# A change to a kernel

A Trainium2 kernel in Tile for eight cores. Each change is traced through the code before it is run; then its result is given, and at the end why.

## The inputs

From the reference program:

~~~python
D_MODEL = 1024
BATCH = 1
SEQ = 2048
DEPTH = 1
MIX_WIDTH = D_MODEL
HEAD_DIM = 64
RWKV_WIDTH = MIX_WIDTH // 2
ATTN_WIDTH = MIX_WIDTH - RWKV_WIDTH
RWKV_HEADS = RWKV_WIDTH // HEAD_DIM
ATTN_HEADS = ATTN_WIDTH // HEAD_DIM
DECAY_LORA = 64
AAA_LORA = 64
GATE_LORA = 128
DILATED_PAIRS = ((128, 1), (512, 4), (2048, 16))
ATTN_BLOCK = 128
D_FF = -(-8 * D_MODEL // (3 * 256)) * 256
NORM_EPS = 1e-6
GN_EPS = 64e-5
RWKV_SHIFT_COLS = 3 * RWKV_WIDTH + DECAY_LORA + AAA_LORA + GATE_LORA
IN_COLS = RWKV_SHIFT_COLS + 3 * ATTN_WIDTH
kernel_name = 'hybrid_rwkv7_dilated_attn'
_first_inputs = setup_float32
_narrow_inputs = setup_float32
~~~

The reference program's inputs, by name, type and shape, before any split over the cores:

~~~text
x: bfloat16 [1, 2048, 1024]
mix_norm_g: bfloat16 [1, 1024]
w_in: bfloat16 [1, 1024, 3328]
mu_shift: bfloat16 [1, 1792]
decay_w0: bfloat16 [1, 512]
decay_w2: bfloat16 [1, 64, 512]
iclr_a0: bfloat16 [1, 512]
iclr_a2: bfloat16 [1, 64, 512]
gate_g2: bfloat16 [1, 128, 512]
k_k: bfloat16 [1, 512]
k_a: bfloat16 [1, 512]
r_k: bfloat16 [1, 8, 64]
ln_x_w: bfloat16 [1, 512]
ln_x_b: bfloat16 [1, 512]
attn_out_g: bfloat16 [1, 512]
w_out: bfloat16 [1, 1024, 1024]
ffn_norm_g: bfloat16 [1, 1024]
w_gate: bfloat16 [1, 1024, 2816]
w_up: bfloat16 [1, 1024, 2816]
w_down: bfloat16 [1, 2816, 1024]
final_norm_g: bfloat16 [1024]
~~~

## The kernel

This version passes the check below.

~~~python
import concourse.bass as bass
import concourse.tile as tile
from concourse import mybir
from concourse.kernels.custom_comms.mesh import (
    tile_mesh_allgather_device,
    tile_mesh_alltoall_device,
)
FP = mybir.dt.float32
BF = mybir.dt.bfloat16
ACT = mybir.ActivationFunctionType
ALU = mybir.AluOpType
AX = mybir.AxisListType
P = 128
SEQ = 2048
D = 1024
DFF = 2816
NF = DFF // P
NT = SEQ // P
GROUPS = [list(range(8))]
DECAY_C = 0.6065306597126334
NEG = -1.0e30
NPRE = 3
def input_shard_spec():
    eight = ("core_a", "core_b", "hbm")
    return {
        "decay_w0": (None, eight),
        "decay_w2": (None, None, eight),
        "iclr_a0": (None, eight),
        "iclr_a2": (None, None, eight),
        "gate_g2": (None, None, eight),
        "k_k": (None, eight),
        "k_a": (None, eight),
        "r_k": (None, eight, None),
        "ln_x_w": (None, eight),
        "ln_x_b": (None, eight),
        "attn_out_g": (None, eight),
    }
def kernel(tc, ins, outs):
    nc = tc.nc
    out = outs[0]
    dump = globals().get("DUMP") or (lambda *a: None)
    V, S, G, T = nc.vector, nc.scalar, nc.gpsimd, nc.tensor
    pid = nc.sync.partition_id()
    def act(o, i, f, **kw):
        return S.activation(o, i, f, **kw)
    with tc.sbuf_pool(name="keep", bufs=1) as keep:
        def bank(shape=(P, 512), dt=FP, tag="p"):
            return psp.tile(list(shape), dt, tag=tag, bufs=banks[tag], name=tag)
        ident = keep.tile([P, P], BF, name="ident")
        G.memset(ident[:], 1.0)
        G.affine_select(ident[:], ident[:], [[1, P]], ALU.is_equal, 0.0, base=0, channel_multiplier=-1)
        eps6 = keep.tile([P, 1], FP, name="eps6")
        G.memset(eps6[:], 1e-6)
        epsg = keep.tile([P, 1], FP, name="epsg")
        G.memset(epsg[:], 64e-5)
        usc = keep.tile([P, 1], FP, name="usc")
        G.memset(usc[:], 0.125)
        G.memset(usc[64:65, :], 1e-3)
        mhalf = keep.tile([P, 8], FP, name="mhalf")
        G.memset(mhalf[:], -0.5)
        ycat = keep.tile([P, SEQ], BF, name="ycat")
        xo = keep.tile([P, 2, D], BF, name="xo")
        rc = keep.tile([P, 8, 256], BF, name="rc")
        wt_cm = tc.sbuf_pool(name="wts", bufs=1, side="right")
        wts = wt_cm.__enter__()
        wgs = [wts.tile([P, 8, 256], BF, name=f"wg{i}") for i in range(NPRE)]
        wus = [wts.tile([P, 8, 256], BF, name=f"wu{i}") for i in range(NPRE)]
        mid_cm = tc.sbuf_pool(name="mid", bufs=1)
        mid = mid_cm.__enter__()
        mid2_cm = tc.sbuf_pool(name="mid2", bufs=1, side="right")
        mid2 = mid2_cm.__enter__()
        rkT = mid2.tile([P, SEQ], BF, name="rkT")
        vvT = mid2.tile([P, SEQ], BF, name="vvT")
        qT = mid.tile([P, SEQ], BF, name="qT")
        kT = mid.tile([P, SEQ], BF, name="kT")
        lx = mid.tile([P, 2, SEQ], BF, name="lx")
        lor, xg = lx[:, 0, :], lx[:, 1, :]
        bh = mid.tile([P, NT, 2, 64], BF, name="bh")
        kh = mid.tile([P, NT, 2, 64], BF, name="kh")
        qy = mid.tile([P, SEQ], BF, name="qy")
        Sst = mid.tile([P, 2 * NT + 1, 64], BF, name="Sst")
        chunk_ind = mid.tile([P, 2], BF, name="chunk_ind")
        va = [mid.tile([P, NT, 65], BF, name=f"va{i}") for i in range(3)]
        S32 = [mid.tile([64, 64], FP, name=f"S32{i}") for i in range(2)]
        PmB = [[mid.tile([P, 4, P], BF, name=f"PmB{g}{l}") for l in range(5)] for g in range(2)]
        X0 = [mid.tile([P, 4, P], BF, name=f"X0{g}") for g in range(2)]
        bm4 = mid.tile([P, 4], BF, name="bm4")
        e32 = mid.tile([P, 32], BF, name="e32")
        Cv = mid.tile([P, 192], BF, name="Cv")
        Ck = mid.tile([P, 192], BF, name="Ck")
        banks = {"p": 8}
        ps_cm = tc.psum_pool(name="psa", bufs=1)
        psp = ps_cm.__enter__()
        col = lambda ap: ap.rearrange("o c -> c o")
        prm = keep
        with tc.sbuf_pool(name="pa", bufs=1) as pa:
            xin = ins["x"]
            wi = ins["w_in"]
            for m in range(2):
                nc.sync.dma_start(xo[:, m, :], xin[0, bass.ds(pid * 256 + m * P, P), :])
            first = pa.tile([P, 8], BF, name="first")
            V.memset(first[:], 1.0)
            V.memset(first[:, 0:1], 0.0)
            xp = pa.tile([P, 8], BF, name="xp")
            nc.sync.dma_start(xp[:], xin[0, bass.ds((pid * 256 + 2047) % 2048, 1), :].rearrange("o (k p) -> p (o k)", p=P))
            pmask = pa.tile([P, 1], BF, name="pmask")
            nc.sync.dma_start(pmask[:], first[:, bass.ds(pid, 1)])
            g_mix = prm.tile([P, 8], BF, name="g_mix")
            nc.sync.dma_start(g_mix[:], ins["mix_norm_g"][0, :].rearrange("(k p) -> p k", p=P))
            w_in = pa.tile([P, 8, 640], BF, name="w_in")
            def load_w(dst, ncol, off):
                nc.sync.dma_start(
                    w_in[:, :, dst : dst + ncol],
                    wi[0, :, bass.ds(off, ncol)].rearrange("(k p) c -> p k c", p=P),
                )
            nc.sync.dma_start(w_in[:, :, 384:640], wi[0, :, 1536:1792].rearrange("(k p) c -> p k c", p=P))
            mu_b = prm.tile([P, 4], BF, name="mu_b")
            V.memset(mu_b[:], 0.0)
            mu = ins["mu_shift"]
            nc.sync.dma_start(mu_b[:, 2:3], col(mu[0:1, 1536:1664]))
            nc.sync.dma_start(mu_b[:, 3:4], col(mu[0:1, 1664:1792]))
            for dst, off in ((256, 1792), (320, 2304), (0, 0), (64, 512), (128, 1024), (192, 2816)):
                load_w(dst, 64, pid * 64 + off)
            nc.sync.dma_start(mu_b[0:64, 0:1], col(mu[0:1, bass.ds(pid * 64, 64)]))
            nc.sync.dma_start(mu_b[64:128, 0:1], col(mu[0:1, bass.ds(pid * 64 + 512, 64)]))
            nc.sync.dma_start(mu_b[0:64, 1:2], col(mu[0:1, bass.ds(pid * 64 + 1024, 64)]))
            bd = prm.tile([P, P], BF, name="bd")
            V.memset(bd[:], 0.0)
            nc.sync.dma_start(bd[0:64, 0:64], ins["decay_w2"][0])
            nc.sync.dma_start(bd[64:128, 64:128], ins["iclr_a2"][0])
            g2 = prm.tile([P, 64], BF, name="g2")
            nc.sync.dma_start(g2[:], ins["gate_g2"][0])
            brow = prm.tile([P, 4, 2, 64], BF, name="brow")
            V.memset(brow[:], 0.0)
            nc.sync.dma_start(brow[0:1, :, 0, :], ins["decay_w0"][0:1, :].unsqueeze(1).to_broadcast([1, 4, 64]))
            nc.sync.dma_start(brow[0:1, :, 1, :], ins["iclr_a0"][0:1, :].unsqueeze(1).to_broadcast([1, 4, 64]))
            hp = prm.tile([P, 5, 64], BF, name="hp")
            nc.sync.dma_start(hp[:, 0, :], ins["k_k"][0, :].partition_broadcast(P))
            nc.sync.dma_start(hp[:, 1, :], ins["k_a"][0, :].partition_broadcast(P))
            nc.sync.dma_start(hp[:, 2, :], ins["r_k"][0, 0, :].partition_broadcast(P))
            nc.sync.dma_start(hp[:, 3, :], ins["ln_x_w"][0, :].partition_broadcast(P))
            nc.sync.dma_start(hp[:, 4, :], ins["ln_x_b"][0, :].partition_broadcast(P))
            lnw = prm.tile([P, 4], BF, name="lnw")
            nc.sync.dma_start(lnw[0:64, 2:3], col(ins["attn_out_g"][0:1, :]))
            V.memset(lnw[0:64, 3:4], 0.0)
            nc.sync.dma_start(lnw[64:128, 3:4], col(ins["k_k"][0:1, :]))
            g_ffn = prm.tile([P, 8], BF, name="g_ffn")
            nc.sync.dma_start(g_ffn[:], ins["ffn_norm_g"][0, :].rearrange("(k p) -> p k", p=P))
            gfin = prm.tile([P, D], BF, name="gfin")
            nc.sync.dma_start(gfin[:], ins["final_norm_g"][:].partition_broadcast(P))
            hTo = pa.tile([P, 8, 257], BF, name="hTo")
            hT = pa.tile([P, 8, SEQ], BF, name="hT")
            ssq = pa.tile([P, 4], FP, name="ssq")
            rst = pa.tile([P, 3], FP, name="rst")
            junk = pa.tile([P, 3, D], BF, name="junk")
            gmf = prm.tile([P, 8], FP, name="gmf")
            ones_f = pa.tile([P, P], FP, name="ones_f")
            man_cm = tc.manual_schedule(engines={mybir.EngineType.Pool, mybir.EngineType.DVE, mybir.EngineType.Activation})
            man_cm.__enter__()
            V.memset(ones_f[:], 1.0)
            V.memset(qT[64:128, :], 0.0)
            V.memset(kT[64:128, :], 1.0)
            V.memset(ssq[:], 1.0)
            act(junk[:, 2, 0:1], eps6[:], ACT.Square)
            m_incl = keep.tile([P, P], BF, name="m_incl")
            m_str = keep.tile([P, P], BF, name="m_str")
            m_suf = keep.tile([P, P], BF, name="m_suf")
            for t, op, cm, st in ((m_incl, ALU.is_ge, -1, 1), (m_str, ALU.is_gt, -1, 1), (m_suf, ALU.is_gt, 1, -1)):
                G.memset(t[:], 0.0)
                for q in range(2):
                    sub = t[64 * q : 64 * q + 64, 64 * q : 64 * q + 64]
                    G.memset(sub, 1.0)
                    G.affine_select(sub, sub, [[st, 64]], op, 0.0, base=0, channel_multiplier=cm)
            mask4 = keep.tile([P, 4, P], BF, name="mask4")
            for q, m in enumerate((m_str, m_incl, m_str, m_incl)):
                G.tensor_copy(mask4[:, q, :], m[:])
            V.scalar_tensor_tensor(junk[:, 2, 8:16], xp[:], 1.0, xp[:], ALU.mult, ALU.mult, accum_out=ssq[:, 3:4])
            act(junk[:, 0, :], xo[:, 0, :], ACT.Square, accum_out=ssq[:, 0:1])
            V.scalar_tensor_tensor(junk[:, 1, :], xo[:, 1, :], 1.0, xo[:, 1, :], ALU.mult, ALU.mult, accum_out=ssq[:, 1:2])
            pss = bank([P, 1])
            T.matmul(pss[:], ones_f[:], ssq[:, 3:4], start=True, stop=True)
            V.tensor_copy(ssq[:, 2:3], pss[:])
            V.tensor_scalar(rst[:], ssq[:, 0:3], 1.0 / D, 1e-6, ALU.mult, ALU.add)
            G.tensor_tensor(rst[:], rst[:], mhalf[:, 0:3], ALU.pow)
            dgs = []
            for m in range(2):
                dg = pa.tile([P, P], BF, name=f"dg{m}")
                V.tensor_scalar(dg[:], ident[:], rst[:, m : m + 1], None, ALU.mult)
                dgs.append(dg)
            V.tensor_copy(gmf[:], g_mix[:])
            cc_cm = tc.collective(replica_groups=GROUPS, shared_outs=[hT[:], lx[:]], sems=5)
            cc = cc_cm.__enter__()
            recv = cc.sems
            for d2 in range(4):
                pt = bank([P, 2, 256])
                for d in range(2):
                    for m in range(2):
                        T.matmul(pt[:, d, m * P : (m + 1) * P], xo[:, m, (2 * d2 + d) * P : (2 * d2 + d + 1) * P], dgs[m][:], start=(d == 0 and m == 0), stop=(d == 1 and m == 1), skip_group_check=True)
                for d in range(2):
                    q = 2 * d2 + d
                    if d:
                        act(hTo[:, q, 1:257], pt[:, d, :], ACT.Copy, scale=gmf[:, q : q + 1])
                    else:
                        V.tensor_scalar(hTo[:, q, 1:257], pt[:, d, :], gmf[:, q : q + 1], None, ALU.mult)
                cc.remote_dma_broadcast_einops(hT[:, 2 * d2 : 2 * d2 + 2, :], hTo[:, 2 * d2 : 2 * d2 + 2, 1:257], remote_sem=recv[d2], repeat="R p d t -> S p d (R t)")
            rp = pa.tile([P, 1], FP, name="rp")
            V.tensor_tensor(rp[:], rst[:, 2:3], pmask[:], ALU.mult)
            V.scalar_tensor_tensor(hTo[:, :, 0], xp[:], rp[:], gmf[:], ALU.mult, ALU.mult)
            lvl = {}
            for b in (1, 2, 4, 8, 16, 32):
                m = keep.tile([P, P], BF, name=f"lvl{b}")
                lvl[b] = m
                nb = P // (2 * b)
                G.memset(m[:], 0.0)
                v = m[:].rearrange("p (n two b) -> p n two b", two=2, b=b)[:, :, 0, :]
                G.memset(v, 1.0)
                G.affine_select(v, v, [[-2 * b, nb], [0, b]], ALU.is_ge, 0.0, base=-b, channel_multiplier=1)
                G.affine_select(v, v, [[2 * b, nb], [0, b]], ALU.is_ge, 0.0, base=2 * b - 1, channel_multiplier=-1)
            lvl1t = keep.tile([P, P], BF, name="lvl1t")
            G.memset(lvl1t[:], 0.0)
            v = lvl1t[:].rearrange("p (n two) -> p n two", two=2)[:, :, 1]
            G.memset(v, 1.0)
            G.affine_select(v, v, [[2, P // 2]], ALU.is_equal, 0.0, base=0, channel_multiplier=-1)
            mb_q = keep.tile([P, 3, P], BF, name="mb_q")
            G.memset(mb_q[:], 0.0)
            G.affine_select(mb_q[:, 0, :], mb_q[:, 0, :], [[1, P]], ALU.is_ge, NEG, base=0, channel_multiplier=-1)
            for q in (1, 2):
                G.affine_select(mb_q[:, q, :], mb_q[:, q, :], [[-1, P]], ALU.is_ge, NEG, base=0, channel_multiplier=1)
            mb_k = keep.tile([P, 2, P], BF, name="mb_k")
            G.memset(mb_k[:], 0.0)
            G.affine_select(mb_k[:, 0, :], mb_k[:, 0, :], [[-1, P]], ALU.is_ge, NEG, base=0, channel_multiplier=1)
            G.affine_select(mb_k[:, 1, :], mb_k[:, 1, :], [[1, P]], ALU.is_ge, NEG, base=0, channel_multiplier=-1)
            ones_b = keep.tile([P, P], BF, name="ones_b")
            G.memset(ones_b[:], 1.0)
            inv64 = keep.tile([P, 64], BF, name="inv64")
            G.memset(inv64[:], 1.0 / 64)
            row0 = keep.tile([P, P], BF, name="row0")
            G.memset(row0[:], 0.0)
            G.memset(row0[0:1, :], 1.0)
            G.memset(bm4[:], 1.0)
            G.affine_select(bm4[:], bm4[:], [[-32, 4]], ALU.is_ge, 0.0, base=0, channel_multiplier=1)
            G.affine_select(bm4[:], bm4[:], [[32, 4]], ALU.is_ge, 0.0, base=31, channel_multiplier=-1)
            V.tensor_copy(e32[:], ident[:, 0:32])
            for q in range(1, 4):
                V.tensor_tensor(e32[:], e32[:], ident[:, 32 * q : 32 * q + 32], ALU.add)
            V.tensor_copy(Cv[:, 0:128], ident[:])
            V.memset(Cv[0:64, 128:192], -1.0 / 64)
            V.memset(Cv[64:128, 128:192], 0.0)
            V.tensor_tensor(Cv[:, 128:192], Cv[:, 128:192], ident[:, 0:64], ALU.add)
            V.tensor_copy(Ck[:, 0:128], ident[:])
            V.memset(chunk_ind[:], 0.0)
            V.memset(chunk_ind[0:64, 0:1], 1.0)
            V.memset(chunk_ind[64:128, 1:2], 1.0)
            for i in range(3):
                V.memset(va[i][:, :, 64:65], 1.0)
            V.memset(Sst[0:64, 0, :], 0.0)
            V.memset(S32[0][:], 0.0)
            mu_f = prm.tile([P, 4], FP, name="mu_f")
            mu1 = prm.tile([P, 4], FP, name="mu1")
            V.tensor_copy(mu_f[:, 2:4], mu_b[:, 2:4])
            V.tensor_scalar(mu1[:, 2:4], mu_b[:, 2:4], -1.0, 1.0, ALU.mult, ALU.add)
            lo = pa.tile([P, 2, 256], BF, name="lo")
            for q in range(2):
                pl = bank([P, 257])
                for k in range(8):
                    T.matmul(pl[:], w_in[:, k, 384 + q * P : 512 + q * P], hTo[:, k, :], start=(k == 0), stop=(k == 7))
                tmp = pa.tile([P, 512], FP, tag="tmp", bufs=3, name="tmp")
                act(tmp[:, 0:256], pl[:, 1:257], ACT.Copy, scale=mu1[:, 2 + q : 3 + q])
                V.scalar_tensor_tensor(lo[:, q, :], pl[:, 0:256], mu_f[:, 2 + q : 3 + q], tmp[:, 0:256], ALU.mult, ALU.add)
            act(lo[0:64, 0, :], lo[0:64, 0, :], ACT.Tanh)
            act(lo[:, 1, :], lo[:, 1, :], ACT.Sigmoid)
            cc.remote_dma_broadcast_einops(lx[:], lo[:], remote_sem=recv[4], repeat="R p q t -> S p q (R t)")
            for d2 in range(4):
                cc.wait_inc(recv[d2], 16, acquire=[hT[:, 2 * d2 : 2 * d2 + 2, :]])
            cc.wait_inc(recv[4], 16, acquire=[lx[:]])
            cc_cm.__exit__(None, None, None)
            def after(t):
                G.memset(t, 0.0)
            for i in range(NPRE):
                after(wgs[i][:, 0, 0:1])
                after(wus[i][:, 0, 0:1])
            G.memset(bh[:], 0.0)
            G.memset(kh[:], 0.0)
            G.memset(qy[64:128, :], 0.0)
            G.memset(Sst[64:128], 0.0)
            for t in (X0[0], X0[1], *PmB[0], *PmB[1]):
                G.tensor_copy(t[:], ident[:].unsqueeze(1).to_broadcast([P, 4, P]))
            man_cm.__exit__(None, None, None)
            def load_gu(t, name, i):
                nc.sync.dma_start(t[:], ins[name][0, :, i * 256 : (i + 1) * 256].rearrange("(k p) f -> p k f", p=P))
            for i in range(NPRE):
                load_gu(wgs[i], "w_gate", i)
                load_gu(wus[i], "w_up", i)
            V.tensor_copy(mu_f[:, 0:2], mu_b[:, 0:2])
            V.tensor_scalar(mu1[:, 0:2], mu_b[:, 0:2], -1.0, 1.0, ALU.mult, ALU.add)
            lnf = prm.tile([P, 4], FP, name="lnf")
            V.tensor_copy(lnf[0:64, 2:3], lnw[0:64, 2:3])
            V.tensor_copy(lnf[:, 3:4], lnw[:, 3:4])
            V.tensor_scalar(Ck[:, 128:192], ident[:, 64:128], lnf[:, 3:4], None, ALU.mult)
            gff = prm.tile([P, 8], FP, name="gff")
            V.tensor_copy(gff[:], g_ffn[:])
            last = pa.tile([P, 2], FP, name="last")
            V.memset(last[:], 0.0)
            order = [(2, g) for g in range(4)] + [(0, g) for g in range(4)] + [(1, g) for g in range(4)]
            pps = {}
            def proj(c, lo_, hi_):
                cg, g = c
                if c not in pps:
                    pps[c] = bank()
                for k in range(lo_, hi_):
                    T.matmul(pps[c][:], w_in[:, k, cg * P : (cg + 1) * P], hT[:, k, 512 * g : 512 * g + 512], start=(k == 0), stop=(k == 7))
            for d2 in range(3):
                for c in order[:7]:
                    proj(c, 2 * d2, 2 * d2 + 2)
            for n, c in enumerate(order):
                proj(c, 6 if n < 7 else 0, 8)
                pp = pps[c]
                cg, g = c
                ts = slice(512 * g, 512 * g + 512)
                if cg == 2:
                    act(qT[0:64, ts], pp[0:64, :], ACT.Copy, scale=0.125)
                    V.tensor_copy(kT[0:64, ts], pp[64:128, :])
                    continue
                dst = (rkT, vvT)[cg]
                tmp = pa.tile([P, 512], FP, tag="tmp", bufs=3, name="tmp")
                act(tmp[:], pp[:], ACT.Copy, scale=mu1[:, cg : cg + 1])
                V.scalar_tensor_tensor(dst[:, 512 * g + 1 : 512 * g + 512], pp[:, 0:511], mu_f[:, cg : cg + 1], tmp[:, 1:512], ALU.mult, ALU.add)
                V.scalar_tensor_tensor(dst[:, 512 * g : 512 * g + 1], last[:, cg : cg + 1], mu_f[:, cg : cg + 1], tmp[:, 0:1], ALU.mult, ALU.add)
                V.tensor_copy(last[:, cg : cg + 1], pp[:, 511:512])
            dump("rkT", rkT[:]); dump("vvT", vvT[:]); dump("qT", qT[:]); dump("kT", kT[:]); dump("lx", lx[:])
        ps_cm.__exit__(None, None, None)
        banks = {"p": 4, "a": 3, "c": 1}
        ps_cm = tc.psum_pool(name="psb", bufs=1, reuse_waits="tile")
        psp = ps_cm.__enter__()
        def drive(*streams):
            live = [[s, w, 0.0] for s, w in streams]
            while live:
                cur = min(live, key=lambda e: e[2])
                try:
                    next(cur[0])
                    cur[2] += 1.0 / cur[1]
                except StopIteration:
                    live.remove(cur)
        def run(*gens):
            for gen in gens:
                yield from gen
        def weave(*gens):
            live = list(gens)
            while live:
                for gen in list(live):
                    try:
                        next(gen)
                    except StopIteration:
                        live.remove(gen)
                    else:
                        yield
        with tc.sbuf_pool(name="pb", bufs=1, reuse_waits="tile") as pb:
            pel_cm = tc.sbuf_pool(name="pelt", bufs=1, side="right", reuse_waits="tile")
            pel = pel_cm.__enter__()
            rk = pel.tile([P, NT, 192], BF, name="rk")
            sga = pel.tile([P, NT, P], BF, name="sga")
            vt = pel.tile([P, NT, 64], BF, name="vt")
            bk4 = pb.tile([P, NT, 3, 64], BF, name="bk4")
            av = pb.tile([P, NT, 2, 64], BF, name="av")
            bv = pb.tile([P, NT, 64], BF, name="bv")
            vc = pb.tile([P, NT, 64], BF, name="vc")
            pC = pb.tile([64, 2 * NT], FP, name="pC")
            negm = pb.tile([P, 3, NT], BF, name="negm")
            v4 = vvT[:].rearrange("p (n i r) -> p n r i", n=4, r=4)
            v16 = vvT[:].rearrange("p (i r) -> p r i", r=16)
            def bc(ap, n):
                return ap.unsqueeze(2).to_broadcast([P, n, 64])
            def hb(i, n):
                return hp[:, i, :].unsqueeze(1).to_broadcast([P, n, 64])
            def s_gates():
                for q in range(4):
                    pz = bank()
                    T.matmul(pz[:], row0[:], brow[:].rearrange("p a b c -> p (a b c)"), start=True, stop=False, skip_group_check=True)
                    for j in range(4):
                        t = 4 * q + j
                        T.matmul(pz[:, j * P : (j + 1) * P], lor[:, t * P : (t + 1) * P], bd[:], start=False, stop=(j == 3), skip_group_check=True)
                    act(sga[:, 4 * q : 4 * q + 4, :], pz[:].rearrange("p (a b) -> p a b", a=4), ACT.Sigmoid)
                    yield
                pc = bank([64, 2 * NT], FP)
                for t in range(NT):
                    T.matmul(pc[:, 2 * t : 2 * t + 2], sga[:, t, 0:64], chunk_ind[:], start=(t == 0), stop=(t == NT - 1), skip_group_check=True)
                act(pC[:], pc[:], ACT.Exp, scale=-DECAY_C)
                yield
            def s_vbr():
                for br in (1, 2):
                    for h in range(2):
                        pv = bank([P, 8, P], BF, tag="a")
                        for j in range(8):
                            c = 8 * h + j
                            src = v4[:, c // 4, c % 4, :] if br == 1 else v16[:, c, :]
                            T.transpose(pv[:, j, :], src, ident[:])
                        act(va[br][:, 8 * h : 8 * h + 8, 0:64], pv[:, :, 64:128], ACT.Copy)
                        yield
            ksq = pel.tile([P, 2, NT], FP, name="ksq")
            def s_rk():
                for h in range(4):
                    hs = slice(4 * h, 4 * h + 4)
                    sc = pel.tile([P, 4, 64], BF, tag="sc", bufs=2, name="sc")
                    for u in range(2):
                        us = slice(4 * h + 2 * u, 4 * h + 2 * u + 2)
                        pr = bank([P, 2, 192])
                        for j in range(2):
                            t = 4 * h + 2 * u + j
                            T.matmul(pr[:, j, :], rkT[:, t * P : (t + 1) * P], Ck[:], start=(j == 0), stop=(j == 1), skip_group_check=True)
                        act(rk[:, us, :], pr[:], ACT.Copy)
                        act(sc[:, 2 * u : 2 * u + 2], pr[:, :, 128:192], ACT.Square)
                    V.reduce_sum(ksq[:, 0, hs], sc[:], AX.X)
                    if h % 2:
                        h2 = slice(4 * h - 4, 4 * h + 4)
                        V.tensor_scalar_max(ksq[:, 1, h2], ksq[:, 0, h2], 1e-24)
                        G.tensor_tensor(ksq[:, 1, h2], ksq[:, 1, h2], mhalf[:], ALU.pow)
                    yield
            def s_prep(h):
                H = 4
                hs = slice(H * h, H * h + H)
                for u in range(2):
                    us = slice(H * h + 2 * u, H * h + 2 * u + 2)
                    pr = bank([P, 2, 192])
                    for j in range(2):
                        t = H * h + 2 * u + j
                        T.matmul(pr[:, j, :], vvT[:, t * P : (t + 1) * P], Cv[:], start=(j == 0), stop=(j == 1), skip_group_check=True)
                    act(vt[:, us, :], pr[:, :, 0:64], ACT.Copy)
                    act(va[0][:, us, 0:64], pr[:, :, 64:128], ACT.Copy)
                    act(vc[:, us, :], pr[:, :, 128:192], ACT.Copy)
                yield
                def tl(nm, dt=BF, w=64):
                    return pel.tile([P, H, w] if w else [P, 4, H], dt, tag=nm, bufs=2, name=nm)
                et = [tl(f"e{i}") for i in range(4)]
                kn, kp, bn, sc2 = tl("kn"), tl("kp"), tl("bn"), tl("sc2")
                st = tl("st", FP, 0)
                r3 = lambda a: a.rearrange("p (a b) -> p a b", a=H)
                r_ = rk[:, hs, 0:64]
                k_ = rk[:, hs, 64:128]
                a_ = sga[:, hs, 64:128]
                pi = bank()
                T.matmul(pi[:, 0:256], m_incl[:], sga[:, hs, 0:64], start=True, stop=True)
                T.matmul(pi[:, 256:512], m_str[:], sga[:, hs, 0:64], start=True, stop=True)
                act(et[2][:], r3(pi[:, 0:256]), ACT.Exp, scale=DECAY_C)
                act(et[1][:], r3(pi[:, 256:512]), ACT.Exp, scale=-DECAY_C)
                act(et[0][:], r3(pi[:, 0:256]), ACT.Exp, scale=-DECAY_C)
                yield
                V.scalar_tensor_tensor(kp[:], a_, 1.0, hb(1, H), ALU.subtract, ALU.mult)
                V.scalar_tensor_tensor(kp[:], kp[:], 1.0, k_, ALU.add, ALU.mult)
                V.tensor_mul(bk4[:, hs, 1, :], kp[:], et[2][:])
                V.tensor_mul(bk4[:, hs, 2, :], r_, et[0][:])
                yield
                V.tensor_mul(kn[:], rk[:, hs, 128:192], bc(ksq[:, 1, hs], H))
                V.tensor_mul(av[:, hs, 0, :], kn[:], et[1][:])
                V.scalar_tensor_tensor(bn[:], kn[:], -1.0, a_, ALU.mult, ALU.mult)
                V.tensor_mul(bk4[:, hs, 0, :], bn[:], et[2][:])
                yield
                pf = bank()
                T.matmul(pf[:, 0:256], m_suf[:], sga[:, hs, 0:64], start=True, stop=True)
                act(et[3][:], r3(pf[:, 0:256]), ACT.Exp, scale=-DECAY_C)
                for q in range(2):
                    ps_ = slice(64 * q, 64 * q + 64)
                    G.tensor_mul(bh[ps_, hs, q, :], bn[ps_], et[3][ps_])
                for q in range(2):
                    ps_ = slice(64 * q, 64 * q + 64)
                    G.tensor_mul(kh[ps_, hs, q, :], kp[ps_], et[3][ps_])
                yield
                G.tensor_mul(sc2[:], r_, kp[:])
                G.tensor_mul(sc2[:], sc2[:], hb(2, H))
                V.reduce_sum(st[:, 2, :], sc2[:], AX.X)
                V.tensor_mul(bv[:, hs], vt[:, hs], bc(st[:, 2, :], H))
                G.tensor_tensor(bv[:, hs], bv[:, hs], hb(4, H), ALU.add)
                yield
            q1 = qT[:].rearrange("p (c i) -> p c i", i=P)
            q4 = qT[:].rearrange("p (i r) -> p r i", r=4)
            q16 = qT[:].rearrange("p (i r) -> p r i", r=16)
            k1 = kT[:].rearrange("p (o i) -> p o i", o=1)
            k4 = kT[:].rearrange("p (i r) -> p r i", r=4)
            k16 = kT[:].rearrange("p (i r) -> p r i", r=16)
            def s_max():
                for br in range(2):
                    for c2 in range(8):
                        pS = bank([P, 2, 256], tag="a")
                        for j in range(2):
                            c = 2 * c2 + j
                            if br == 0:
                                n, r, qv, kv = c, 0, q1[:, c, :], k1
                            else:
                                n, r, kv = c // 4, c % 4, k4
                                qv = q4[:, r, n * P : (n + 1) * P]
                            if n == 0:
                                for hf in range(2):
                                    T.matmul(pS[:, j, hf * P : (hf + 1) * P], ident[:], mb_q[:, 1, :], start=(j == 0 and hf == 0), stop=False, skip_group_check=True)
                                    T.matmul(pS[:, j, hf * P : (hf + 1) * P], qv, kv[:, r, 0:P], start=False, stop=True, skip_group_check=True)
                            else:
                                T.matmul(pS[:, j, :], ident[:], mb_q[:, 0:2, :].rearrange("p a b -> p (a b)"), start=(j == 0), stop=False, skip_group_check=True)
                                T.matmul(pS[:, j, :], qv, kv[:, r, (n - 1) * P : (n + 1) * P], start=False, stop=True, skip_group_check=True)
                        V.tensor_reduce(negm[:, br, 2 * c2 : 2 * c2 + 2], pS[:], AX.X, ALU.max, negate=True)
                        yield
                for c4 in range(4):
                    pS = bank([P, 4, P], tag="a")
                    for j in range(4):
                        r = 4 * c4 + j
                        T.matmul(pS[:, j, :], ident[:], mb_q[:, 1, :], start=(j == 0), stop=False, skip_group_check=True)
                        T.matmul(pS[:, j, :], q16[:, r, :], k16[:, r, :], start=False, stop=True, skip_group_check=True)
                    V.tensor_reduce(negm[:, 2, 4 * c4 : 4 * c4 + 4], pS[:], AX.X, ALU.max, negate=True)
                    yield
            def s_rows():
                dm = pb.tile([P, NT, 4], BF, name="dm")
                V.tensor_tensor(dm[:], negm[:, 2, :].unsqueeze(2).to_broadcast([P, NT, 4]), bm4[:].unsqueeze(1).to_broadcast([P, NT, 4]), ALU.mult)
                p2 = bank([4, 512], tag="a")
                for r in range(16):
                    T.matmul(p2[:].rearrange("p (i r) -> p r i", r=16)[:, r, :], dm[:, r, :], e32[:], start=(r == 0), stop=(r == 15), skip_group_check=True)
                row4 = pb.tile([4, 512], BF, name="row4")
                act(row4[:], p2[:], ACT.Copy)
                yield
                p0 = bank([4, 4, P], tag="a")
                p1 = bank([4, 512], tag="a")
                for j in range(4):
                    T.matmul(p0[:, j, :], negm[:, 0, :].rearrange("p (g j) -> p j g", j=4)[:, j, :], ident[:], start=(j == 0), stop=(j == 3), skip_group_check=True)
                    T.matmul(p1[:].rearrange("p (i r) -> p r i", r=4)[:, j, :], negm[:, 1, :].rearrange("p (g j) -> p j g", j=4)[:, j, :], ident[:], start=(j == 0), stop=(j == 3), skip_group_check=True)
                V.tensor_tensor(row4[:], p0[:].rearrange("p a b -> p (a b)"), row4[:], ALU.min)
                V.tensor_tensor(row4[:], p1[:], row4[:], ALU.min)
                nc.sync.dma_start(qT[64:65, :], row4[:])
                yield
            at = pb
            def s_exp():
                pe3 = []
                for c4 in range(4):
                    pS = bank([P, 4, P], tag="a")
                    T.matmul(pS[:], ident[:], mb_k[:, 1, :].unsqueeze(1).to_broadcast([P, 4, P]), start=True, stop=False, skip_group_check=True)
                    for j in range(4):
                        r = 4 * c4 + j
                        T.matmul(pS[:, j, :], k16[:, r, :], q16[:, r, :], start=False, stop=(j == 3), skip_group_check=True)
                    pe = at.tile([P, 4, P], BF, name=f"pe3{c4}")
                    act(pe[:], pS[:], ACT.Exp)
                    pe3.append(pe)
                    yield
                for g in range(4):
                    pu = bank([65, 512], tag="a")
                    u4 = pu[:].rearrange("p (i r) -> p r i", r=4)
                    u16 = pu[:].rearrange("p (i r) -> p r i", r=16)
                    first = True
                    for br in range(2):
                        for prev in range(2):
                            if prev and br and g == 0:
                                continue
                            pS = bank([P, 4, P], tag="a")
                            lo = 1 if (prev and br == 0 and g == 0) else 0
                            T.matmul(pS[:], ident[:], mb_k[:, 0 if prev else 1, :].unsqueeze(1).to_broadcast([P, 4, P]), start=True, stop=False, skip_group_check=True)
                            for j in range(lo, 4):
                                if br == 0:
                                    qv, kv = q1[:, 4 * g + j, :], k1[:, 0, (4 * g + j - prev) * P : (4 * g + j - prev + 1) * P]
                                else:
                                    qv = q4[:, j, g * P : (g + 1) * P]
                                    kv = k4[:, j, (g - prev) * P : (g - prev + 1) * P]
                                T.matmul(pS[:, j, :], kv, qv, start=False, stop=(j == 3), skip_group_check=True)
                            pe = at.tile([P, 4, P], BF, tag="pe", bufs=3, name="pe")
                            act(pe[:, lo:, :], pS[:, lo:, :], ACT.Exp)
                            yield
                            for j in range(lo, 4):
                                vb = va[br][:, (4 * g + j - prev) if br == 0 else 4 * (g - prev) + j, :]
                                dst = pu[:, j * P : (j + 1) * P] if br == 0 else u4[:, j, :]
                                T.matmul(dst, vb, pe[:, j, :], start=first, stop=False, skip_group_check=True)
                                first = False
                    for r in range(16):
                        T.matmul(u16[:, r, :], va[2][:, r, :], pe3[r // 4][:, r % 4, 32 * g : 32 * g + 32], start=False, stop=(r == 15), skip_group_check=True)
                    uT = at.tile([65, 512], FP, tag="uT", bufs=2, name="uT")
                    act(uT[:], pu[:], ACT.Copy)
                    yield
                    ts = slice(512 * g, 512 * g + 512)
                    sq = at.tile([65, 512], BF, tag="sq", bufs=2, name="sq")
                    act(sq[:], uT[:], ACT.Square, scale=usc[0:65, :])
                    pq = bank([P, 4], tag="a")
                    for j in range(4):
                        T.matmul(pq[:, j : j + 1], sq[:, j * P : (j + 1) * P], ones_b[0:65, 0:1], start=(j == 0), stop=(j == 3), skip_group_check=True)
                    rn = at.tile([P, 4], FP, tag="rn", bufs=2, name="rn")
                    V.tensor_copy(rn[:], pq[:])
                    rb = at.tile([P, 4], BF, tag="rb", bufs=2, name="rb")
                    G.tensor_tensor(rb[:], rn[:], mhalf[:, 0:4], ALU.pow)
                    yield
                    prs = bank([64, 4, P], tag="a")
                    for j in range(4):
                        T.matmul(prs[:, j, :], rb[:, j : j + 1].to_broadcast([P, 64]), ident[:], start=(j == 0), stop=(j == 3), skip_group_check=True)
                    V.scalar_tensor_tensor(ycat[64:128, ts], uT[0:64, :], lnf[0:64, 2:3], prs[:].rearrange("p a b -> p (a b)"), ALU.mult, ALU.mult)
                    yield
            lb = lambda m: m[:].unsqueeze(1).to_broadcast([P, 4, P])
            lbi = lambda m: m[:].bitcast(mybir.dt.uint16).unsqueeze(1).to_broadcast([P, 4, P])
            tts, Ts, Xs, Ys, WUs, Mts = {}, {}, {}, {}, {}, {}
            def s_mat(g):
                tg = pb.tile([P, 4, 4, P], BF, tag="tg", bufs=4, name="tg")
                pT = bank([P, 4, P])
                for j in range(4):
                    t = 4 * g + j
                    pt = bank([64, 4, P], BF)
                    T.transpose(pt[:, 0, :], av[:, t, 0, :], ident[:])
                    for q in range(3):
                        T.transpose(pt[:, [2, 3, 1][q], :], bk4[:, t, q, :], ident[:])
                    cl = pb.tile([64, 4, P], BF, tag="cl", bufs=3, name="cl")
                    act(cl[:], pt[:], ACT.Copy)
                    yield
                    pM = bank([P, 4, P])
                    ar = cl[:, 0:2, :].rearrange("p a b -> p (a b)")
                    T.matmul(pM[:, 0:2, :], cl[:, 2, :], ar, start=True, stop=False, skip_group_check=True)
                    T.matmul(pM[:, 2:4, :], cl[:, 3, :], ar, start=False, stop=True, skip_group_check=True)
                    T.matmul(pT[:, j, :], cl[:, 0, :], cl[:, 2, :], start=(j == 0), stop=(j == 3), skip_group_check=True)
                    tt = tg[:, j]
                    tts[t] = tt
                    V.tensor_tensor(tt[:, 0::2, :], pM[:, 0::2, :], mask4[:, 0::2, :], ALU.mult)
                    act(tt[:, 1::2, :], pM[:, 1::2, :], ACT.Copy)
                    G.tensor_tensor(tt[:, 1::2, :], tt[:, 1::2, :], mask4[:, 1::2, :], ALU.mult)
                    yield
                V.copy_predicated(X0[g % 2][:], lbi(lvl[1]), pT[:])
                pA = bank([P, 4, 64])
                for j in range(4):
                    t = 4 * g + j
                    T.matmul(pA[:, j, :], tts[t][:, 2, :], vc[:, t, :], start=(j == 0), stop=(j == 3), skip_group_check=True)
                act(av[:, 4 * g : 4 * g + 4, 1, :], pA[:], ACT.Copy)
                Y = pb.tile([P, 4, P], BF, tag=f"Y{g % 2}", bufs=2, name="Y")
                V.tensor_tensor(Y[:], tg[:, :, 0, :], lb(lvl1t), ALU.mult)
                V.tensor_tensor(Y[:], Y[:], lb(ident), ALU.add)
                Xs[g], Ys[g] = X0[g % 2], Y
                yield
            def s_inv(g):
                X, Y = Xs[g], Ys[g]
                for l, b in enumerate((2, 4, 8, 16, 32)):
                    pP = bank([P, 4, P])
                    for j in range(4):
                        T.matmul(pP[:, j, :], tts[4 * g + j][:, 0, :], X[:, j, :], start=(j == 0), stop=(j == 3), skip_group_check=True)
                    Pm = PmB[g % 2][l]
                    V.copy_predicated(Pm[:], lbi(lvl[b]), pP[:])
                    yield
                    pY = bank([P, 4, P])
                    for j in range(4):
                        T.matmul(pY[:, j, :], Pm[:, j, :], Y[:, j, :], start=(j == 0), stop=(j == 3), skip_group_check=True)
                    if b != 32:
                        pX = bank([P, 4, P])
                        Xn = pb.tile([P, 4, P], BF, tag=f"X{g % 2}", bufs=2, name="Xn")
                        for j in range(4):
                            T.matmul(pX[:, j, :], Y[:, j, :], Pm[:, j, :], start=(j == 0), stop=(j == 3), skip_group_check=True)
                        if g % 2:
                            act(Xn[:], pX[:], ACT.Copy)
                        else:
                            V.tensor_copy(Xn[:], pX[:])
                    Yn = pb.tile([P, 4, P], BF, tag=f"Y{g % 2}", bufs=2, name="Yn")
                    act(Yn[:], pY[:], ACT.Copy)
                    X, Y = Xn, Yn
                    yield
                pW = bank([P, 4, P])
                for j in range(4):
                    T.matmul(pW[:, j, :], Y[:, j, :], av[:, 4 * g + j].rearrange("p a b -> p (a b)"), start=(j == 0), stop=(j == 3), skip_group_check=True)
                WU = pb.tile([P, 4, P], BF, tag="WU", bufs=4, name="WU")
                act(WU[:], pW[:], ACT.Copy)
                WUs[g] = WU
                yield
                pMt = bank([P, 4, P])
                for j in range(4):
                    T.matmul(pMt[:, j, :], WU[:, j, :], bh[:, 4 * g + j].rearrange("p a b -> p (a b)"), start=(j == 0), stop=(j == 3), skip_group_check=True)
                Mt = pb.tile([P, 4, P], BF, tag="Mt", bufs=4, name="Mt")
                act(Mt[:], pMt[:], ACT.Copy)
                Mts[g] = Mt
                yield
                pQ = bank([64, 4, P])
                for j in range(4):
                    t = 4 * g + j
                    T.matmul(pQ[:, j, :], WU[:, j, 0:64], tts[t][:, 1, :], start=(j == 0), stop=False, skip_group_check=True)
                    T.matmul(pQ[:, j, :], bk4[:, t, 2, :], ident[:], start=False, stop=(j == 3), skip_group_check=True)
                act(qy[0:64, 512 * g : 512 * g + 512], pQ[:].rearrange("p a b -> p (a b)"), ACT.Copy)
                yield
            def s_chain(g):
                WU, Mt = WUs[g], Mts[g]
                pN = bank([64, 8, 64], tag="c")
                for j in range(4):
                    t = 4 * g + j
                    for q in range(2):
                        T.matmul(pN[:, 2 * j + q, :], bh[:, t, q, :], WU[:, j, 64:128], start=(j == 0 and q == 0), stop=False, skip_group_check=True)
                        T.matmul(pN[:, 2 * j + q, :], kh[:, t, q, :], vc[:, t, :], start=False, stop=False, skip_group_check=True)
                yield
                for j in range(4):
                    for q in range(2):
                        c = 8 * g + 2 * j + q
                        T.matmul(pN[:, 2 * j + q, :], Mt[:, j, 64 * q : 64 * q + 64], Sst[:, c, :], start=False, stop=True, skip_group_check=True)
                        so, sn = S32[c % 2], S32[(c + 1) % 2]
                        V.scalar_tensor_tensor(Sst[0:64, c + 1, :], so[:], pC[:, c : c + 1], pN[:, 2 * j + q, :], ALU.mult, ALU.add)
                        V.scalar_tensor_tensor(sn[:], so[:], pC[:, c : c + 1], pN[:, 2 * j + q, :], ALU.mult, ALU.add)
                        yield
            def s_out(g):
                WU = WUs[g]
                pO = bank([P, 4, 64])
                for j in range(4):
                    t = 4 * g + j
                    T.matmul(pO[:, j, :], tts[t][:, 1, :], WU[:, j, 64:128], start=(j == 0), stop=False, skip_group_check=True)
                    T.matmul(pO[:, j, :], tts[t][:, 3, :], vc[:, t, :], start=False, stop=False, skip_group_check=True)
                    for q in range(2):
                        T.matmul(pO[64 * q : 64 * q + 64, j, :], qy[:, t * P + 64 * q : t * P + 64 * q + 64], Sst[:, 2 * t + q, :], start=False, stop=True, skip_group_check=True)
                ts = slice(512 * g, 512 * g + 512)
                sqy = at.tile([P, 4, 64], BF, tag="sqy", bufs=2, name="sqy")
                act(sqy[:], pO[:], ACT.Square, scale=0.125)
                rn = at.tile([P, 4], FP, tag="rno", bufs=2, name="rn")
                V.reduce_sum(rn[:], sqy[:], AX.X)
                V.tensor_scalar_add(rn[:], rn[:], 64e-5)
                G.tensor_tensor(rn[:], rn[:], mhalf[:, 0:4], ALU.pow)
                pg = bank([P, 4, 64])
                for j in range(4):
                    T.matmul(pg[:, j, :], xg[:, (4 * g + j) * P : (4 * g + j + 1) * P], g2[:], start=(j == 0), stop=(j == 3), skip_group_check=True)
                yield
                t1 = at.tile([P, 4, 64], FP, tag="t1", bufs=2, name="t1")
                yv = at.tile([P, 4, 64], BF, tag="yv", bufs=2, name="yv")
                V.tensor_mul(t1[:], pO[:], bc(rn[:], 4))
                V.tensor_mul(t1[:], t1[:], hb(3, 4))
                V.tensor_tensor(t1[:], t1[:], bv[:, 4 * g : 4 * g + 4], ALU.add)
                V.tensor_tensor(yv[:], t1[:], pg[:], ALU.mult)
                pt = bank([64, 4, P], BF)
                for j in range(4):
                    T.transpose(pt[:, j, :], yv[:, j, :], ident[:])
                act(ycat[0:64, ts], pt[:].rearrange("p a b -> p (a b)"), ACT.Copy)
                yield
            main = run(
                s_rk(), s_gates(), s_prep(0), weave(s_mat(0), s_prep(1)), s_mat(1),
                weave(s_inv(0), s_inv(1), run(s_prep(2), s_mat(2), s_prep(3), s_mat(3))),
                weave(s_inv(2), s_inv(3), run(s_chain(0), s_out(0), s_chain(1), s_out(1))),
                s_chain(2), s_out(2), s_chain(3), s_out(3),
            )
            side = run(s_max(), s_vbr(), s_rows(), s_exp())
            drive((main, 2.2), (side, 1.0))
            dump("ycat", ycat[:])
            pel_cm.__exit__(None, None, None)
            mid2_cm.__exit__(None, None, None)
            wo_cm = tc.sbuf_pool(name="wo", bufs=1, side="right", reuse_waits="tile")
            wop = wo_cm.__enter__()
            w_out = wop.tile([P, 8, D], BF, name="w_out")
            wo = ins["w_out"][0]
            nc.sync.dma_start(w_out[0:64, :, :], wo[0:512, :].rearrange("(r c) d -> c r d", c=64))
            nc.sync.dma_start(w_out[64:128, :, :], wo[512:1024, :].rearrange("(r c) d -> c r d", c=64))
            for i in range(NPRE, NPRE + 2):
                if len(wgs) <= i:
                    wgs.append(wop.tile([P, 8, 256], BF, name=f"wg{i}"))
                    load_gu(wgs[i], "w_gate", i)
                if i == NPRE:
                    wus.append(wop.tile([P, 8, 256], BF, name=f"wu{i}"))
                    load_gu(wus[i], "w_up", i)
        mid_cm.__exit__(None, None, None)
        ps_cm.__exit__(None, None, None)
        banks = {"p": 8}
        ps_cm = tc.psum_pool(name="psc", bufs=1, reuse_waits="tile")
        psp = ps_cm.__enter__()
        with tc.sbuf_pool(name="pc", bufs=1, reuse_waits="tile") as pcp:
            man_cm = tc.manual_schedule(engines={mybir.EngineType.Pool})
            man_cm.__enter__()
            tile_mesh_alltoall_device(tc, rc[:], ycat[:].rearrange("p (s f) -> p s f", s=8), replica_groups=GROUPS)
            x2 = pcp.tile([P, 2, D], FP, name="x2")
            ss = pcp.tile([P, 8], FP, name="ss")
            x2b = pcp.tile([P, 2, D], BF, name="x2b")
            h2 = pcp.tile([P, 8, 256], BF, name="h2")
            junk = pcp.tile([P, D], BF, name="junkc")
            aT = pcp.tile([P, NF, 256], BF, name="aT")
            ob = pcp.tile([P, 2, D], BF, name="ob")
            for i in range(NPRE, NF // 2):
                for lst, name in ((wgs, "w_gate"), (wus, "w_up")):
                    if len(lst) > i:
                        continue
                    t = pcp.tile([P, 8, 256], BF, name=f"{name}{i}")
                    after(t[:, 0, 0:1])
                    lst.append(t)
                    load_gu(t, name, i)
            wd = []
            for f in range(NF // 2):
                t = pcp.tile([P, 2, D], BF, name=f"wd{f}")
                after(t[:, 0, 0:1])
                wd.append(t)
                nc.sync.dma_start(t[:], ins["w_down"][0, f * 256 : (f + 1) * 256, :].rearrange("(f p) d -> p f d", p=P))
            man_cm.__exit__(None, None, None)
            def rstd(dst, src):
                V.tensor_scalar(dst, src, 1.0 / D, 1e-6, ALU.mult, ALU.add)
                G.tensor_tensor(dst, dst, mhalf[:, 0:1], ALU.pow)
            dgs = []
            for m in range(2):
                for n in range(2):
                    po = bank()
                    for r in range(8):
                        T.matmul(po[:], rc[:, r, m * P : (m + 1) * P], w_out[:, r, n * 512 : (n + 1) * 512], start=(r == 0), stop=(r == 7))
                    V.tensor_tensor(x2[:, m, n * 512 : (n + 1) * 512], po[:], xo[:, m, n * 512 : (n + 1) * 512], ALU.add)
                act(junk[:], x2[:, m, :], ACT.Square, accum_out=ss[:, m : m + 1])
                V.tensor_copy(x2b[:, m, :], x2[:, m, :])
                rstd(ss[:, 2 + m : 3 + m], ss[:, m : m + 1])
                dg = pcp.tile([P, P], BF, name=f"dgc{m}")
                V.tensor_scalar(dg[:], ident[:], ss[:, 2 + m : 3 + m], None, ALU.mult)
                dgs.append(dg)
            for k2 in range(4):
                pt = bank([P, 2, 256])
                for k in range(2):
                    for m in range(2):
                        T.matmul(pt[:, k, m * P : (m + 1) * P], x2b[:, m, (2 * k2 + k) * P : (2 * k2 + k + 1) * P], dgs[m][:], start=(k == 0 and m == 0), stop=(k == 1 and m == 1), skip_group_check=True)
                for k in range(2):
                    kk_ = 2 * k2 + k
                    if k:
                        act(h2[:, kk_, :], pt[:, k, :], ACT.Copy, scale=gff[:, kk_ : kk_ + 1])
                    else:
                        V.tensor_scalar(h2[:, kk_, :], pt[:, k, :], gff[:, kk_ : kk_ + 1], None, ALU.mult)
            dump("h2", h2[:]); dump("x2", x2[:])
            for f in range(NF):
                pf = bank([P, 2, 256])
                for q, w in enumerate((wgs, wus)):
                    for k in range(8):
                        T.matmul(pf[:, q, :], w[f // 2][:, k, (f % 2) * P : (f % 2 + 1) * P], h2[:, k, :], start=(k == 0 and q == 0), stop=(k == 7), skip_group_check=True)
                sl = pcp.tile([P, 256], BF, tag="sl", bufs=3, name="sl")
                act(sl[:], pf[:, 0, :], ACT.Silu)
                V.tensor_tensor(aT[:, f, :], pf[:, 1, :], sl[:], ALU.mult)
            wo_cm.__exit__(None, None, None)
            wt_cm.__exit__(None, None, None)
            with tc.sbuf_pool(name="fin", bufs=1, side="right", reuse_waits="tile") as fin:
                every = [fin.tile([P, 8, D], BF, name=f"every{m}") for m in range(2)]
                for m in range(2):
                    for n in range(2):
                        pd = bank()
                        for f in range(NF):
                            T.matmul(pd[:], aT[:, f, m * P : (m + 1) * P], wd[f // 2][:, f % 2, n * 512 : (n + 1) * 512], start=(f == 0), stop=(f == NF - 1))
                        V.tensor_tensor(x2[:, m, n * 512 : (n + 1) * 512], pd[:], x2[:, m, n * 512 : (n + 1) * 512], ALU.add)
                    act(junk[:], x2[:, m, :], ACT.Square, accum_out=ss[:, 4 + m : 5 + m])
                    rstd(ss[:, 6 + m : 7 + m], ss[:, 4 + m : 5 + m])
                    V.scalar_tensor_tensor(ob[:, m, :], x2[:, m, :], ss[:, 6 + m : 7 + m], gfin[:], ALU.mult, ALU.mult)
                    tile_mesh_allgather_device(tc, every[m][:], ob[:, m, :], "R p d -> S p R d", replica_groups=GROUPS)
                    for r in range(8):
                        nc.sync.dma_start(out[0, r * 256 + m * P : r * 256 + (m + 1) * P, :], every[m][:, r])
        ps_cm.__exit__(None, None, None)
~~~

## The check

Each version is built for the chip and then run in the instruction-level simulator with its race detector on. The run must end, and the outputs must be finite and agree with the reference within bounds. A version can fail by a data race, a semaphore race, a deadlock, NaN or inf, wrong values, a read of memory that it has not written, or a refusal by the build. The simulator fills memory that was never written with NaN and refuses most reads of bytes that still belong to an earlier tile. Tile gives a tile its slot at its first write; tiles of one tag take their slots in the order in which the code first writes them, while other ready work may be reordered; a deadlock over slots is found when the kernel is built.

## Change 1, to the kernel above

~~~diff
--- before.py
+++ after.py
@@ -669,6 +669,7 @@
             def s_chain(g):
                 WU, Mt = WUs[g], Mts[g]
                 pN = bank([64, 8, 64], tag="c")
+                prev = None
                 for j in range(4):
                     t = 4 * g + j
                     for q in range(2):
@@ -678,10 +679,12 @@
                 for j in range(4):
                     for q in range(2):
                         c = 8 * g + 2 * j + q
-                        T.matmul(pN[:, 2 * j + q, :], Mt[:, j, 64 * q : 64 * q + 64], Sst[:, c, :], start=False, stop=True, skip_group_check=True)
+                        mm = T.matmul(pN[:, 2 * j + q, :], Mt[:, j, 64 * q : 64 * q + 64], Sst[:, c, :], start=False, stop=True, skip_group_check=True)
+                        if prev is not None:
+                            tc.declare_no_dep(mm.ins, prev.ins, reason="other columns of the bank")
                         so, sn = S32[c % 2], S32[(c + 1) % 2]
                         V.scalar_tensor_tensor(Sst[0:64, c + 1, :], so[:], pC[:, c : c + 1], pN[:, 2 * j + q, :], ALU.mult, ALU.add)
-                        V.scalar_tensor_tensor(sn[:], so[:], pC[:, c : c + 1], pN[:, 2 * j + q, :], ALU.mult, ALU.add)
+                        prev = V.scalar_tensor_tensor(sn[:], so[:], pC[:, c : c + 1], pN[:, 2 * j + q, :], ALU.mult, ALU.add)
                         yield
             def s_out(g):
                 WU = WUs[g]
@@ -721,7 +724,7 @@
                 s_chain(2), s_out(2), s_chain(3), s_out(3),
             )
             side = run(s_max(), s_vbr(), s_rows(), s_exp())
-            drive((main, 2.2), (side, 1.0))
+            drive((run(main, side), 1.0))
             dump("ycat", ycat[:])
             pel_cm.__exit__(None, None, None)
             mid2_cm.__exit__(None, None, None)
~~~

### Trace

1. The diff, hunk by hunk.
 - Hunk 1 adds `prev = None` in `s_chain`, a Python name reset for every g.
 - Hunk 2 keeps the chain matmul as `mm`. From the second trip on it calls `tc.declare_no_dep(mm.ins, prev.ins, ...)`, where `prev` is the second VectorE instruction of the previous trip. It concerns bank pN (tag "c", one buffer), `Sst`, `S32` and `pC`.
 - Hunk 3 replaces two driven streams with `run(main, side)`, one tuple of weight 1.0. It changes emission order over tags "p" (4), "a" (3) and "c" (1).

2. Is `drive((run(main, side), 1.0))` a well-formed call? `drive(*streams)` receives one pair, and `for s, w in streams` unpacks it into the generator and 1.0. The loop calls `next` until `StopIteration` and removes the entry. Both generators run completely, main first.

3. Does main read anything that side writes? Main reads rk, sga, bk4, av, bv, vc, qy, Sst and pC. All are written in main or before the streams. `s_vbr` writes `va[1]` and `va[2]`, and `s_rows` writes dm, row4 and row 64 of qT; only side uses these. `va[0]` and `lnf` are written before `s_exp` in the new order. No read moved ahead of its writer.

4. Can the new order exhaust a tag? Main takes "p" and "c"; `s_max`, `s_vbr`, `s_rows` and `s_exp` take only "a". SBUF tags are also separate: side has pe, uT, sq, rn, rb; main has tg, cl, X, Y, WU, Mt, sqy, rno, t1, yv. Order within each tag is unchanged, because main's own weaves are untouched. In `s_exp`, pu plus successive pS tiles fit in three banks. No slot cycle arises here.

5. Hunk 2, trips by hand for g = 0.
 - c = 0 (j=0, q=0): `prev` is None. The matmul writes pN columns 0..63. STT1 reads them and writes `Sst[0:64, 1, :]`; STT2 reads the same columns and writes `S32[1]`. `prev` becomes STT2(0).
 - c = 1 (j=0, q=1): mm(1) reads `Sst[:, 1, :]` and writes pN columns 64..127. Its edge to STT2(0) is declared absent.
 - c = 4 (j=2, q=0): mm(4) writes slice 4 while `prev` is STT2(3), a reader of slice 3.
 - c = 7 (j=3, q=1): mm(7) writes slice 7 and `prev` is STT2(6), a reader of slice 6.
 For g = 3 the last trip is c = 31, with `prev` = STT2(30).

6. Do mm and `prev` share bytes? Slices k and k-1 are disjoint, so the values do not conflict, as the reason string says. The size of pN is 8·64·4 = 2048 bytes, exactly one bank. Both accesses use partitions 0..63, quadrants 0 and 1 of that bank.

7. Does disjoint columns suffice? The Trainium skill's PSUM page says no: a TensorE write and a VectorE read in the same bank and quadrant at once raise `PSUM_COLLISION`, even on disjoint columns, and hardware does not arbitrate. An order between them is therefore still needed.

8. Does another edge supply that order? mm(1) needs STT1(0), through `Sst[:, 1, :]`. VectorE is strict FIFO and STT1(0) stands before STT2(0), so finishing STT1(0) says nothing about STT2(0). mm(1) does not touch `S32`, so no edge comes from there. The older reader STT2(c-2) is closed, since it precedes STT1(c-1) in the queue. STT2(c-1) alone stays open.

9. How likely is actual overlap? STT1(c-1) completes and releases mm(c); STT2(c-1) is the next VectorE instruction emitted by the chain and reads the same bank. Its inputs `so`, pC and the PSUM slice are already available. Both therefore become runnable at the same point. This recurs on seven trips in each of four chains. An unrelated PE wait on a later VectorE tick could order some trips by chance, but no printed line makes one for all 28.

10. What of the hand-over of the "c" bank between chains? The next pN is first written after the release of the old one, which covers all of its accessors. The removed edge names only mm and `prev` inside one g, so this reuse stays ordered.

11. Weighing. The stream change closes, and the operands of mm and the two STT instructions are unchanged. The open place is mm(c) writing bank pN with nothing ordering it after STT2(c-1), which reads that bank and those quadrants. The forecast is a PSUM bank conflict reported by the race detector, first in `s_chain(0)` near c = 1. The residual chance of passing is that the check compares only overlapping bytes, which the printed lines do not show.

Verdict before the run: it fails with a data race (chance of passing: 15 in 100).

### Result

The version failed with a data race.

~~~text
concourse.bass_interp.WorkerRaceCondition: Worker process crashed during simulation: 1 (exit code 1), 2 (exit code 1), 3 (exit code 1), 4 (exit code 1), 5 (exit code 1), 6 (exit code 1), 7 (exit code 1), 8 (exit code 1)
Worker 1 raised bass_rust.PsumBankConflict: PSUM bank conflict (core 0): DVE READ(c_1441) and the earlier PE WRITE(c_1441) both use PSUM bank 4, partitions 0-31, and nothing orders them: the earlier instruction is PE instruction #1129 and engine DVE is only synchronized with PE instructions through #1113. Two engines may not access one 2048-byte PSUM bank within the same 32-partition quadrant at the same time, reads included and whether or not their bytes overlap (here partitions 0-63 on PE and 0-63 on DVE): the bank is one single-ported RAM per partition and the hardware does not arbitrate. O [cut]
Prior Instruction I-1501 :  PE Matmult wait:S[DVE_88]>=171 out=[dt.float32@c_1441_set+64:[[512, 64], [1, 64]]] in=[dt.bfloat16@Sst_137_set+64:[[2112, 128], [1, 64]], dt.bfloat16@Mt_1254_set+64:[[512, 128], [1, 64]]] start_tensor_calc=False stop_tensor_calc=True tile_size=(128, 64) tile_position=(0, 0) ldweights=False  layer=timed_kernel
Current Instruction I-1488 : DVE TensorScalarPtr out=[dt.float32@S321_143_set:[[64, 64], [1, 64]]] in=[dt.float32@S320_142_set:[[64, 64], [1, 64]], dt.float32@pC_634_set:[[32, 64], [1, 1]], dt.float32@c_1441_set:[[512, 64], [1, 64]]] op0=AluOpType.mult reverse0=False op1=AluOpType.add reverse1=False apply_transpose=False is_tensor_scalar_addr=False is_scalar_tensor_tensor=True is_tensor_tensor_scan=False negate_second_output=False  update:S[DVE_88]++1 layer=timed_kernel
Prior Instruction Traceback:
File "kernel.py", line 727, in kernel
~~~

## Trying a fix

Steps 7 and 8 found this: I-1501 is mm(1), writing pN slice 1 (+64); I-1488 is STT2(0), reading slice 0. The edge removed by `declare_no_dep` was their only order. Alternating slices between two banks removes the conflict without that wait; "a" gives up one bank.

~~~diff
--- before.py
+++ after.py
@@ -330,5 +330,5 @@
             dump("rkT", rkT[:]); dump("vvT", vvT[:]); dump("qT", qT[:]); dump("kT", kT[:]); dump("lx", lx[:])
         ps_cm.__exit__(None, None, None)
-        banks = {"p": 4, "a": 3, "c": 1}
+        banks = {"p": 4, "a": 2, "c": 2}
         ps_cm = tc.psum_pool(name="psb", bufs=1, reuse_waits="tile")
         psp = ps_cm.__enter__()
@@ -669,21 +669,18 @@
             def s_chain(g):
                 WU, Mt = WUs[g], Mts[g]
-                pN = bank([64, 8, 64], tag="c")
-                prev = None
+                pN = [bank([64, 4, 64], tag="c") for q in range(2)]
                 for j in range(4):
                     t = 4 * g + j
                     for q in range(2):
-                        T.matmul(pN[:, 2 * j + q, :], bh[:, t, q, :], WU[:, j, 64:128], start=(j == 0 and q == 0), stop=False, skip_group_check=True)
-                        T.matmul(pN[:, 2 * j + q, :], kh[:, t, q, :], vc[:, t, :], start=False, stop=False, skip_group_check=True)
+                        T.matmul(pN[q][:, j, :], bh[:, t, q, :], WU[:, j, 64:128], start=(j == 0), stop=False, skip_group_check=True)
+                        T.matmul(pN[q][:, j, :], kh[:, t, q, :], vc[:, t, :], start=False, stop=False, skip_group_check=True)
                 yield
                 for j in range(4):
                     for q in range(2):
                         c = 8 * g + 2 * j + q
-                        mm = T.matmul(pN[:, 2 * j + q, :], Mt[:, j, 64 * q : 64 * q + 64], Sst[:, c, :], start=False, stop=True, skip_group_check=True)
-                        if prev is not None:
-                            tc.declare_no_dep(mm.ins, prev.ins, reason="other columns of the bank")
+                        T.matmul(pN[q][:, j, :], Mt[:, j, 64 * q : 64 * q + 64], Sst[:, c, :], start=False, stop=True, skip_group_check=True)
                         so, sn = S32[c % 2], S32[(c + 1) % 2]
-                        V.scalar_tensor_tensor(Sst[0:64, c + 1, :], so[:], pC[:, c : c + 1], pN[:, 2 * j + q, :], ALU.mult, ALU.add)
-                        prev = V.scalar_tensor_tensor(sn[:], so[:], pC[:, c : c + 1], pN[:, 2 * j + q, :], ALU.mult, ALU.add)
+                        V.scalar_tensor_tensor(Sst[0:64, c + 1, :], so[:], pC[:, c : c + 1], pN[q][:, j, :], ALU.mult, ALU.add)
+                        V.scalar_tensor_tensor(sn[:], so[:], pC[:, c : c + 1], pN[q][:, j, :], ALU.mult, ALU.add)
                         yield
             def s_out(g):
~~~

mm(c) and STT2(c-1) now use different banks; STT2(c-2), on mm(c)'s bank, precedes STT1(c-1), which mm(c) awaits. Each bank gets its own `start=True`. The total stays 4+2+2 = 8 banks. The risk is tag "a" at two: `s_rows` holds p0 and p1, and `s_exp` holds pu with one other tile, so two suffice. A later fault hidden by the crash remains possible, but a pass is likely. Chance of passing: 87 in 100.

The patched version passed the check.

The pass bears out that separate banks let mm(c) run without waiting for STT2(c-1), in the simulator; the patched version was not run on a chip. The patch cures the fault and keeps the change's aim, though the declaration itself goes. It gives up one bank of tag "a", and so room for overlap among the tiles of `side`. The smaller "a" was not run alone. The printed code shows no second place to mend.

## Why change 1 failed

The deciding rule stands in the message and in the Trainium skill's PSUM page: two engines may not use one bank in one 32-partition quadrant at once, disjoint bytes included. Before the change, the tracked same-bank edge ordered the pair.

On trn2 the results could be wrong whenever the two accesses overlap in time: that page reports PSUM_COLLISION and wrong reads for a TensorE write against a VectorE read, disjoint columns included.

The trace in hindsight. Steps 7 and 8 decided it: disjoint columns do not excuse one bank, and the `Sst` edge covers only the earlier VectorE instruction. Steps 9 and 11 had placed it well, near c = 1. The result settles step 11's doubt whether the check compares only overlapping bytes: the message says "whether or not their bytes overlap". The patched version leaves the `drive` line alone, which supports steps 2 to 4 on the stream order in the simulator, now with two "a" banks where step 4 counted three.

To carry over. When a change declares no dependency between two engines' accesses to PSUM because their columns differ, compare bank and 32-partition quadrant instead. Where both match, check which instruction the remaining edges really wait for.
